# A change to a kernel

A Trainium2 kernel in raw Bass. Each change is traced through the code before it is run; then its result is given, and at the end why.

## The inputs

From the reference program:

~~~python
D_MODEL = 1024
BATCH = 1
SEQ = 512
DEPTH = 2
GLA_HEADS = 4
GLA_DK = 64
GLA_DV = 128
GLA_RANK = 16
GLA_TAU = 16.0
GLA_CHUNK = 64
DIFF_HEADS = 4
DIFF_DH = 64
DIFF_DV = 2 * DIFF_DH
Q_BLOCK = 128
A_QK = GLA_HEADS * GLA_DK
A_V = GLA_HEADS * GLA_DV
B_QK = DIFF_HEADS * 2 * DIFF_DH
B_V = DIFF_HEADS * DIFF_DV
EVEN_IN = 2 * A_QK + 2 * A_V + GLA_RANK + 2 * B_QK + B_V
EVEN_MIX = A_V + B_V
DIL_PATTERNS = ((128, 1), (512, 4), (2048, 16))
DIL_GROUPS = 3
DIL_HEADS = 4
DIL_DH = 128
ODD_IN = DIL_GROUPS * 3 * DIL_HEADS * DIL_DH
ODD_MIX = DIL_HEADS * DIL_DH
D_FF = 2816
CONV_W = 3
EPS = 1e-6
N_EVEN = (DEPTH + 1) // 2
N_ODD = DEPTH // 2
GRID_W = 64
CTX_LEN = 256
HEAD_DIM = 64
ATTN_WIDTH = D_MODEL // 2
N_Q_HEADS = ATTN_WIDTH // HEAD_DIM
N_KV_HEADS = 2
Q_GROUP = N_Q_HEADS // N_KV_HEADS
KV_WIDTH = N_KV_HEADS * HEAD_DIM
ATTN_SCALE = HEAD_DIM ** -0.5
ROPE_THETA = 10000.0
POOL_WINDOWS = (2, 4, 8, 16)
POOL_WIDTH = D_MODEL - ATTN_WIDTH
CHUNK = 128
N_MOD = 9
def setup_inputs(seed=0):
    out = dict(first_inputs(seed))
    for name, value in second_inputs(seed + 1).items():
        if name != "x":
            out[name + "_2"] = value
    return out
def setup_inputs(seed=0):
    import zlib
    import numpy as np
    out = dict(_drawn_inputs(seed))
    spreads = {}
    factors = {'norm_ffn': 2.999,
     'ev_b_a': 2.961,
     'ev_gla_gain': 6.311,
     'ev_dq_gain': 4.566,
     'ev_dk_gain': 4.969,
     'ev_lq1': 6.184,
     'ev_lk1': 8.0,
     'ev_diff_gain': 4.793,
     'od_q_gain': 8.0,
     'od_k_gain': 8.0,
     'ffn_conv_b': 6.192,
     'ctx_2': 8.0,
     'c_ctx_2': 4.253,
     'b_mod_2': 5.589,
     'norm_g_2': 3.245,
     'qk_norm_g_2': 8.0,
     'pool_scale_2': 8.0,
     'v_norm_g_2': 21.575,
     'b_sp_2': 31.081,
     'ev_lq2': 8.0,
     'ev_lk2': 8.0}
    for name, (base, spread) in spreads.items():
        noise = np.random.default_rng([zlib.crc32(name.encode()), seed]).standard_normal(out[name].shape)
        drawn = base * np.exp(spread * noise) if base else spread * noise
        out[name] = __import__('jax').numpy.asarray(drawn.astype(out[name].dtype))
    for name, factor in factors.items():
        out[name] = (out[name] * factor).astype(out[name].dtype)
    return out
~~~

## The kernel

This version passes the check below. Parts that the changes do not touch are left out, as marked.

~~~python
from contextlib import ExitStack
import numpy as np
import concourse.bass as bass
from concourse import mybir
F32 = mybir.dt.float32
F32R = mybir.dt.float32r
U32 = mybir.dt.uint32
ALU = mybir.AluOpType
ACT = mybir.ActivationFunctionType
AX_X = mybir.AxisListType.X
P = 128
D = 1024
DC = D // P
S = 512
TT = S // P
CTX = 256
FF = 2816
FC = FF // P
# ... lines 19 to 71 left out
SPLIT = {}
# ... lines 73 to 77 left out
    SPLIT[_name] = (_n, _k)
# ... lines 79 to 87 left out
NPAR = _n
# ... lines 89 to 94 left out
SM_MAX, SM_SUM = 8, 12
# ... lines 96 to 102 left out
def build(nc, stream, mod_stream, c_rows, params, xT, ctxT, keep, k_even, k_odd, k_a, w_a2, pool_w, w_spT, b_sp, out):
    def ts(i, n):
        return bass.ts(i, n)
    with ExitStack() as es:
# ... lines 107 to 111 left out
        h_hi = sb("h_hi", [P, DC, S], F32R)
# ... lines 113 to 116 left out
        stg = sb("stg", [P, 2, S])
# ... lines 118 to 120 left out
        par = sb("par", [P, NPAR])
# ... lines 122 to 125 left out
        ident_r = sb("ident_r", [P, P], F32R)
        causal_r = sb("causal_r", [P, P], F32R)
        small = sb("small", [P, 64])
        crow = sb("crow", [P, 2, D])
        mraw = sb("mraw", [P, 2, D])
        ident = kp[:, KC_IDENT:KC_IDENT + P]
# ... lines 132 to 147 left out
        stgh = stg[:].rearrange("p b (h n) -> p (b h) n", n=HS)
        (aq, ak, sag, bq, bk, av, bv, arT, wa2, ke, gt, decay, attm, gb, kk, kkT, gst) = scope([
            ("aq", [P, 2, S]), ("ak", [P, 2, S]), ("sag", [P, 4, S]), ("bq", [P, 4, S]), ("bk", [P, 4, S]),
            ("av", [P, TT, S]), ("bv", [P, TT, S]), ("arT", [16, S]), ("wa2", [16, 256]), ("ke", [P, NEVEN]),
            ("gt", [P, 4, S]), ("decay", [P, 2, 8]), ("attm", [P, 2, S]), ("gb", [P, 2, S]), ("kk", [P, 2, S]),
            ("kkT", [P, 2, S]), ("gst", [P, 2, 7, P])])
        _, *dtmp = scope([("below", [P, 24 * S + S + 256 + NEVEN + 4 * S + 16 + 2 * S]),
                          ("dP", [P, 2, 2 * S]), ("dW", [P, 2, S]), ("dWT", [P, 2, S])])
        oq, okk, ov, ko, ko_r, oP, oW, oWT, oo = scope([
            ("oq", [P, 6, S]), ("okk", [P, 6, S]), ("ov", [P, 3, TT, 256]), ("ko", [P, NODD]), ("ko_r", [P, NODD], F32R),
            ("oP", [P, 2, 768]), ("oW", [P, 2, 768]), ("oWT", [P, 2, 768]), ("oo", [P, 4, S])])
# ... lines 159 to 165 stand in the diff
            ("u", [P, 8, S]), ("vt", [P, TT, D]), ("wsp", [P, 8, P]), ("bsp", [P, 8, P]), ("sv", [P, 2, S]),
            ("vss", [P, 16])])
        pairs = [es.enter_context(nc.psum_tensor(f"banks{i}", [P, 2, 512], F32)) for i in range(4)]
        flat = [p_[:].rearrange("p b n -> p (b n)") for p_ in pairs]
        bank = [pairs[i // 2][:, i % 2, :] for i in range(8)]
        acc = [[bank[0], bank[1]], [bank[2], bank[3]]]
        aux = bank[4:8]
# ... lines 173 to 178 left out
        stg_ready = sem("stg_ready")
# ... lines 180 to 209 left out
        def att_sems(n):
            return {k: sem(f"{n}_{k}") for k in ("scores", "negmax", "probs", "weights", "turned", "copied", "mixed",
                                                 "taken")}
        def hn_sems(n):
            return {k: sem(f"{n}_{k}") for k in ("sq", "stat", "rstd", "out")}
        sem_diff, sem_odd, sem_a = att_sems("diff"), att_sems("odd"), att_sems("rope")
# ... lines 216 to 220 left out
            n += k
        gla = {k: sem(f"gla_{k}") for k in ("la", "abs", "b", "eb", "kk", "turned", "copied", "kv", "state", "att",
                                            "masked", "out", "taken", "lastdiff")}
        lam_sem = {k: sem(f"lam_{k}") for k in ("prod", "sum", "exp")}
        rope = {k: sem(f"rope_{k}") for k in ("rot", "done")}
        poolm = {k: sem(f"poolm_{k}") for k in ("diff", "mixed")}
# ... lines 227 to 233 stand in the diff
            r = NORM_ROUND[norm]
            if r is None:
                e.wait_ge(ctx_loaded if norm == "ctx0" else x_loaded[c], 16)
            else:
                e.wait_ge(x_written, written(r, c, first_half))
        def w_hi(s):
# ... lines 240 to 246 left out
        def norm_scale(norm, c):
            if norm in PLAIN:
                return par[:, PLAIN[norm] + c:PLAIN[norm] + c + 1]
# ... lines 250 to 261 left out
        def _(sp):
# ... lines 263 to 279 left out
            sp.wait_ge(stg_ready, SPLIT["conv1"][0] + 1)
# ... lines 281 to 287 left out
        def _(pe):
            mm = nc.tensor.matmul
# ... lines 290 to 306 left out
            def unit_ready(norm, u):
                pe.wait_ge(hi_done, SPLIT[norm][0] + u + 1)
                pe.wait_ge(lo_done, SPLIT[norm][0] + u + 1)
            def stat(norm, k):
# ... lines 311 to 315 left out
                mm(aux[0][:, a:b], mean_of[D], ss[:, a:b], start=True, stop=True).then_inc(stat_done, 1)
# ... lines 317 to 429 left out
            def attention(sems, n0, end, scores, nblocks, w_ap, mix):
                def score(n):
                    if n >= n0 + 2:
                        pe.wait_ge(sems["probs"], n - 1)
                    scores(n, acc[n % 2]).then_inc(sems["scores"], 1)
                def turn(n):
                    pe.wait_ge(sems["weights"], n + 1)
                    if n >= 1:
                        pe.wait_ge(sems["copied"], n)
                    for b in range(nblocks(n)):
                        last = nc.tensor.transpose(aux[b // 4][:, (b % 4) * P:(b % 4) * P + P],
                                                   w_ap[:, n % 2, b * P:(b + 1) * P], ident)
                    last.then_inc(sems["turned"], 1)
                def mixed(n):
                    pe.wait_ge(sems["copied"], n + 1)
                    mix(n).then_inc(sems["mixed"], 1)
                score(n0)
                score(n0 + 1)
                for n in range(n0, end):
                    if n + 2 < end:
                        score(n + 2)
                    turn(n)
                    if n > n0:
                        mixed(n - 1)
                mixed(end - 1)
            def masked(dst, lhsT, rhs, col, mask):
                mm(dst, lhsT, rhs, start=True, stop=False)
                w = mask.shape[1]
                return mm(dst[:, col:col + w], ident_r[:], mask, start=False, stop=True)
# ... lines 459 to 477 left out
            for p in range(2):
# ... lines 479 to 481 left out
                last.then_inc(gla["turned"], 1)
            pe.wait_ge(gla["copied"], 2)
# ... lines 484 to 493 left out
            def gla_att(hd):
                p, b = hd // 2, 64 * (hd % 2)
                if hd >= 2:
                    pe.wait_ge(gla["masked"], hd - 1)
                for t in range(TT):
                    tk = slice(t * P, (t + 1) * P)
                    last = mm(aux[hd % 2][:, tk], ak[b:b + 64, p, tk], aq[b:b + 64, p, tk], start=True, stop=True)
# ... lines 501 to 503 left out
            for hd in range(4):
# ... lines 505 to 507 left out
                pe.wait_ge(gla["masked"], hd + 1)
                if hd >= 2:
                    pe.wait_ge(gla["taken"], hd - 1)
                o = aux[2 + hd % 2]
                for t in range(TT):
                    tk = slice(t * P, (t + 1) * P)
                    last = mm(o[:, tk], av[:, t, hd * P:(hd + 1) * P], attm[:, hd % 2, tk], start=True, stop=False,
                              skip_group_check=True)
                    for n in (2 * t, 2 * t + 1):
                        if n:
                            last = mm(o[:, 64 * n:64 * n + 64], gst[b:b + 64, p, n - 1, :],
                                      aq[b:b + 64, p, 64 * n:64 * n + 64], start=False, stop=True,
                                      skip_group_check=True)
                last.then_inc(gla["out"], 1)
            head_stats("gla", range(4), 128)
            pe.wait_ge(lam_sem["prod"], 1)
            mm(aux[2][:, 0:2], ones, small[:, 0:2], start=True, stop=True).then_inc(lam_sem["sum"], 1)
            pe.wait_ge(hn["out"], HN["qk"][0] + 8)
# ... lines 526 to 533 stand in the diff
                if t == 0 and hd >= 2:
                    pe.wait_ge(sem_diff["taken"], hd - 1)
                for b in range(t + 1):
                    last = mm(aux[2 + hd % 2][:, t * P:(t + 1) * P], bv[:, b, hd * P:(hd + 1) * P],
                              dtmp[2][:, n % 2, b * P:(b + 1) * P], start=(b == 0), stop=(b == t))
                return last
            pe.wait_ge(masks_ready, 2)
            attention(sem_diff, 0, 16, diff_scores, lambda n: DIFF_U[n][1] + 1, dtmp[1], diff_mix)
            head_stats("diff", range(4), 128)
            halved("cffn0", h_hi, h_lo, DC, SPLIT["even"][0])
            ffn("conv0", S, lead=2)
            last_halved("conv0", "mix1")
            for ps in range(2):
                s = slab_of(f"odd_in{ps}")
                for i in range(6):
                    if ps or i >= 2:
                        slab_out(s + i, (s + i) % 2, h_hi, h_lo, DC, S)
                    if i:
                        head_stats(f"odd{ps}", [2 * i - 2, 2 * i - 1], 128)
                for g in range(3):
                    cls = [slice(t * P, (t + 1) * P) if g == 0 else slice(t, S, 4) for t in range(4)]
# ... lines 555 to 559 left out
                def odd_scores(n, dst):
                    hh, r = ODD_U[n % 8]
                    masked(dst[0], oq[:, hh, r:S:4], okk[:, hh, :], 0, ko_r[:, KO_NEAR + r * S:KO_NEAR + (r + 1) * S])
# ... lines 563 to 566 left out
                def odd_mix(n):
                    hh, r = ODD_U[n % 8]
                    if r == 0 and n // 4 >= 2:
                        pe.wait_ge(sem_odd["taken"], n // 4 - 1)
# ... lines 571 to 576 left out
                attention(sem_odd, 8 * ps, 8 * ps + 8, odd_scores, lambda n: 6, oW, odd_mix)
# ... lines 578 to 604 left out
            def rotate(i):
# ... lines 606 to 608 left out
                src = qa[:, i, :] if i < 4 else kall[:, CTX:]
                mm(aux[2 + i % 2][:], ka[:, KA_ROT:KA_ROT + P], src, start=True, stop=True).then_inc(rope["rot"], 1)
# ... lines 611 to 613 left out
            slab_out(s + 3, (s + 3) % 2, h_hi, h_lo, DC, S)
# ... lines 615 to 617 left out
            slab_out(s + 4, (s + 4) % 2, h_hi, h_lo, DC, S)
# ... lines 619 to 622 left out
            for kc in range(DC):
                pe.wait_ge(hc_hi_done, kc + 1)
                pe.wait_ge(hc_lo_done, kc + 1)
                three(acc[slot][0][:, 0:CTX], w_tile(whi, slot, kc, 0), w_tile(wlo, slot, kc, 0), hc_hi[:, kc, :],
                      hc_lo[:, kc, :], kc == 0, kc == 7)
            for i in range(2):
                o = acc[slot][1][:, P * i:P * i + P]
                for kc in range(DC):
                    a_h, a_l = hc_hi[:, kc, i * P:(i + 1) * P], hc_lo[:, kc, i * P:(i + 1) * P]
                    mm(o, a_h, w_tile(whi, slot, kc, 1), start=(kc == 0), stop=False)
                    mm(o, a_l, w_tile(whi, slot, kc, 1), start=False, stop=False)
                    last = mm(o, a_h, w_tile(wlo, slot, kc, 1), start=False, stop=(kc == 7))
            last.then_inc(slab_done, 1)
            head_stats("ctx", [0], 64, CTX)
# ... lines 637 to 663 stand in the diff
            ffn("ffn10", S, lead=2)
            last_halved("ffn10", "m11")
            s = slab_of("c_in")
            for i in range(2, 6):
                slab_tokens(s + i, (s + i) % 2, toks)
            for i in (6, 7):
                slab_out(s + i, (s + i) % 2, h_hi, h_lo, DC, S)
            pe.wait_ge(cmix["v"], TT)
            pe.wait_ge(stage_loaded, 112)
            for g in range(8):
                if g >= 2:
                    pe.wait_ge(cmix["sv"], g - 1)
                for t in range(TT):
                    last = mm(aux[2 + g % 2][:, t * P:(t + 1) * P], vt[:, t, g * P:(g + 1) * P], wsp[:, g, :],
                              start=True, stop=True)
                last.then_inc(cmix["mixed"], 1)
            halved("m12", h_hi, h_lo, DC, SPLIT["c"][0])
# ... lines 681 to 683 left out
        def _(act):
            step = [0]
            def link(ins):
                step[0] += 1
                ins.then_inc(act_step, 1)
                act.wait_ge(act_step, step[0])
            A = nc.scalar.activation
            def split_next(s, i2=0):
                if s + 2 < NSLAB:
                    act.wait_ge(raw_loaded[s % 2], 16 * ((s + 2) // 2 + 1) + 8 * i2)
                    act.wait_ge(slab_done, s + 1 + i2)
                    A(whi[:, s % 2, :], raw[:, s % 2, :], ACT.Copy).then_inc(whi_done, 1)
            def square(norm, k):
                c, a, b = SUMS[norm][k]
                x_ready(act, norm, c, first_half=(a == 0 and b == HS and norm in HALVED))
                if k == 0:
                    if STAT_AT[norm]:
                        act.wait_ge(stat_done, STAT_AT[norm])
                    dst = ss[:, a:b]
                else:
                    if k >= 3:
                        act.wait_ge(sum_done, SUM_AT[norm] + k - 2)
                    dst = sq[:, k % 2, a:b]
                A(dst, res[TOKENS[norm]][:, c, a:b], ACT.Square).then_inc(sq_ready, 1)
            def split_extra(s):
                act.wait_ge(raw_loaded[s % 2], 16 * (s // 2 + 1))
                A(w_hi(s), raw[:, s % 2, :], ACT.Copy).then_inc(whi_done, 1)
# ... lines 711 to 717 left out
            def inverse(name, k=0):
# ... lines 719 to 723 left out
                inv_rms(aux[0][:, a:b], r, r).then_inc(rstd_ready, 1)
            def unit_hi(norm, u):
                c, a, b = UNITS[norm][u]
                n = SPLIT[norm][0] + u
                act.wait_ge(stg_ready, n + 1)
                shift = norm_shift(norm, c)
                if shift is None:
                    A(h_hi[:, c, a:b], stgh[:, u % 4, :], ACT.Copy).then_inc(hi_done, 1)
                else:
                    A(h_hi[:, c, a:b], stgh[:, u % 4, :], ACT.Identity, bias=shift).then_inc(hi_done, 1)
# ... lines 734 to 761 left out
            def split_hi(n, dst, T=S):
                act.wait_ge(stg_ready, n + 1)
                A(dst, stg[:, n % 2, 0:T], ACT.Copy).then_inc(hi_done, 1)
# ... lines 765 to 768 left out
            def head_inverse(n, T=S):
# ... lines 770 to 773 left out
                inv_rms(aux[n % 2][:, 0:T], r, r).then_inc(hn["rstd"], 1)
# ... lines 775 to 802 left out
            def ffn(name, kind, T, layer, middle=None, early=None, each=None):
                s0, n0 = slab_of(name), SPLIT[name][0]
                def chunk(s, slot, c, i2, n, dst):
# ... lines 806 to 812 left out
                    if kind == "conv":
                        wc = PC["conv_w"] + layer * 3 * 2 * FC
                        bc = PC["conv_b"] + layer * 2 * FC
                        act.wait_ge(stg_ready, n - 1 + i2)
                        A(cg[:, b, 0:T], g, ACT.Identity, scale=par[:, bass.ds(wc + 2 * 2 * FC + c + i2, 1)],
                          bias=par[:, bass.ds(bc + c + i2, 1)]).then_inc(center_done, 1)
                        A(cv[:, b, 0:T], v, ACT.Identity, scale=par[:, bass.ds(wc + 2 * 2 * FC + FC + c + i2, 1)],
                          bias=par[:, bass.ds(bc + FC + c + i2, 1)]).then_inc(center_done, 1)
                    else:
                        act.wait_ge(stg_ready, n - 1 + i2)
# ... lines 823 to 829 left out
                    act.wait_ge(stg_ready, n + 1 + i2)
                    A(dst, stg[:, b, 0:T], ACT.Copy).then_inc(hi_done, 1)
# ... lines 832 to 867 left out
            def attention(sems, n0, end, width, ncomp, scale, p_ap, wt_ap):
                def expo(n):
                    act.wait_ge(sems["negmax"], n + 1)
                    if n >= n0 + 2:
                        act.wait_ge(sems["weights"], n - 1)
                    b = n % 2
                    for c in range(ncomp):
                        w = width(n)
                        last = A(p_ap[:, b, c * S:c * S + w], flat[b][:, c * S:c * S + w], ACT.Exp, scale=scale,
                                 bias=small[:, SM_MAX + 2 * b + c:SM_MAX + 2 * b + c + 1],
                                 accum_out=small[:, SM_SUM + 4 * b + c:SM_SUM + 4 * b + c + 1])
                    last.then_inc(sems["probs"], 1)
                def copy(n):
                    act.wait_ge(sems["turned"], n + 1)
                    if n >= 2:
                        act.wait_ge(sems["mixed"], n - 1)
                    w = width(n)
                    A(wt_ap[:, n % 2, 0:w], flat[2][:, 0:w], ACT.Copy).then_inc(sems["copied"], 1)
                expo(n0)
                for n in range(n0, end):
                    if n + 1 < end:
                        expo(n + 1)
                    copy(n)
# ... lines 891 to 896 left out
            act.dma_start(par[:], params).then_inc(par_loaded, 16)
# ... lines 898 to 901 left out
            for b in range(2):
                act.wait_ge(raw_loaded[b], 16)
                A(whi[:, b, :], raw[:, b, :], ACT.Copy).then_inc(whi_done, 1)
# ... lines 905 to 928 left out
            def gla_pair(p):
# ... lines 930 to 934 left out
                A(kk[:, p, :], gt[:, 1, :], ACT.Ln, bias=ones[:, 0:1]).then_inc(gla["abs"], 1)
# ... lines 936 to 941 left out
                A(gt[:, 3, :], gt[:, 2, :], ACT.Exp, scale=1.0 / 16).then_inc(gla["lastdiff"], 1)
            for i in range(4):
                s = slab_of("even_in", 9 + i)
                act.wait_ge(slab_done, s + 1)
                dst = (av, av, bv, bv)[i]
# ... lines 947 to 954 left out
            for p in range(2):
                act.wait_ge(gla["turned"], p + 1)
                A(kkT[:, p, :], aux[2 + p][:], ACT.Copy).then_inc(gla["copied"], 1)
            head_norm("gla", [gt[:, j, :] for j in range(4)], ready=lambda i: act.wait_ge(gla["taken"], i + 1))
# ... lines 959 to 961 left out
            A(small[:, 2:4], aux[2][:, 0:2], ACT.Exp).then_inc(lam_sem["exp"], 1)
            attention(sem_diff, 0, 16, lambda n: (DIFF_U[n][1] + 1) * P, 2, 0.125, dtmp[0], dtmp[2])
            head_norm("diff", [bq[:, j, :] for j in range(4)], ready=lambda i: act.wait_ge(sem_diff["taken"], i + 1))
# ... lines 965 to 972 left out
            for ps in range(2):
                nm = f"odd_in{ps}"
                if ps:
                    act.wait_ge(sem_odd["mixed"], 8)
# ... lines 977 to 988 left out
                attention(sem_odd, 8 * ps, 8 * ps + 8, lambda n: 768, 1, 128.0 ** -0.5, oP, oWT)
# ... lines 990 to 1010 left out
            def m00_units(k):
                for u in m00_units_at(k):
                    c, a, b = UNITS["m00"][u]
                    act.wait_ge(m00_y, u + 1)
                    A(h_hi[:, c, a:b], stgh[:, 1 + 2 * (u % 2), :], ACT.Identity, bias=norm_shift("m00", c))\
# ... lines 1016 to 1025 left out
            for i in range(2):
                take("a_in", i, qa[:, 2 * i, :])
                head_step("a", 2 * i, slab_of("a_in", i), [qa[:, 2 * i, :], qa[:, 2 * i + 1, :]])
            act.dma_start(wpool[:], pool_w.rearrange("g p n -> p g n")).then_inc(stage_loaded, 16)
            act.wait_ge(ctx_normed, 8)
            for c in range(4):
                A(hc_hi[:, c, :], cx[:, c, :], ACT.Copy).then_inc(hc_hi_done, 1)
            take("a_in", 2, kall[:, CTX:])
            head_step("a", 4, slab_of("a_in", 2), [kall[:, CTX:]])
            for c in range(4, 8):
                A(hc_hi[:, c, :], cx[:, c, :], ACT.Copy).then_inc(hc_hi_done, 1)
            take("a_in", 3, pp[:, 0, 8:8 + S])
            head_inverse(HN["a"][0] + 4)
            take("a_in", 4, pp[:, 2, 8:8 + S])
            act.wait_ge(slab_done, slab_of("ctx_kv") + 1)
            head_square(HN["ctx"][0], acc[slab_of("ctx_kv") % 2][0][:, 0:CTX], CTX)
            take("ctx_kv", 0, kall[:, 0:CTX], w=CTX)
# ... lines 1043 to 1051 stand in the diff
            ffn("ffn10", "swiglu", S, 0)
            halved("m11", ACT.Gelu_apprx_tanh)
            def c_u(i):
                s = slab_of("c_in", i if i < 2 else i + 4)
                act.wait_ge(slab_done, s + 1)
                for j in range(2):
                    A(u[:, 2 * i + j, :], acc[s % 2][j][:], ACT.Gelu_apprx_tanh)
# ... lines 1059 to 1063 left out
            for i in range(4):
                s = slab_of("c_in", 2 + i)
                act.wait_ge(slab_done, s + 1)
                for j in range(2):
                    A(vt[:, 2 * j:2 * j + 2, 256 * i:256 * i + 256],
                      acc[s % 2][j][:].rearrange("p (t n) -> p t n", n=256), ACT.Gelu_apprx_tanh)
# ... lines 1070 to 1072 left out
            for t in range(TT):
                A(sv[:].rearrange("p b n -> p (b n)"), vt[:, t, :], ACT.Square, accum_out=vss[:, t:t + 1])\
                    .then_inc(cmix["ss"], 1)
                act.wait_ge(cmix["ss"], t + 1)
            link(A(vss[:, 4:8], vss[:, 0:4], ACT.Ln, scale=1.0 / D, bias=par[:, PC["eps"]:PC["eps"] + 1]))
            A(vss[:, 8:12], vss[:, 4:8], ACT.Exp, scale=-0.5).then_inc(cmix["rs"], 1)
            act.wait_ge(cmix["rs"], 1)
            for t in range(2):
                A(vt[:, t, :], vt[:, t, :], ACT.Copy, scale=vss[:, 8 + t:9 + t]).then_inc(cmix["v"], 1)
# ... lines 1082 to 1089 left out
        def _(dve):
            V = nc.vector
            step = [0]
            def link(ins):
                step[0] += 1
                ins.then_inc(dve_step, 1)
                dve.wait_ge(dve_step, step[0])
# ... lines 1097 to 1103 left out
            def stg_free(n):
                if n >= 2:
                    dve.wait_ge(hi_done, n - 1)
                    dve.wait_ge(lo_done, n - 1)
# ... lines 1108 to 1117 left out
            def unit_y(norm, u):
# ... lines 1119 to 1126 left out
                V.scalar_tensor_tensor(out=stgh[:, u % 4, :], in0=res[TOKENS[norm]][:, c, a:b], scalar=norm_scale(norm, c),
                                       in1=rstd[:, RSTD_SLOT[norm], a:b], op0=ALU.mult, op1=ALU.mult)\
                    .then_inc(stg_ready, 1)
            def unit_lo(norm, u):
                c, a, b = UNITS[norm][u]
                dve.wait_ge(hi_done, SPLIT[norm][0] + u + 1)
# ... lines 1133 to 1145 left out
            def residual_half(s, r, gate, first_half, order):
# ... lines 1147 to 1151 left out
                for j in range(2):
# ... lines 1153 to 1157 left out
                    if gate is None:
                        ins = V.tensor_tensor(y, ps, y, ALU.add)
                    else:
                        ins = V.scalar_tensor_tensor(out=y, in0=ps, scalar=gates[:, gate, c:c + 1], in1=y, op0=ALU.mult,
# ... lines 1162 to 1198 left out
            def residual(s, r, T, gate):
                i = s[1]
                dve.wait_ge(slab_done, s[0] + i + 1)
                for j in range(2):
# ... lines 1203 to 1206 left out
                    if gate is None:
                        ins = V.tensor_tensor(y[:, c, :], ps, y[:, c, :], ALU.add)
                    else:
                        ins = V.scalar_tensor_tensor(out=y[:, c, :], in0=ps, scalar=gates[:, gate, c:c + 1],
# ... lines 1211 to 1230 left out
            def adapt(norms, halves):
                for n, ly, j, w in norms:
                    k = 72 * ly + 8 * (3 * j + 1)
                    g = par[:, PC["norm_g"] + 24 * ly + 8 * j:PC["norm_g"] + 24 * ly + 8 * j + 8]
                    V.scalar_tensor_tensor(out=modA[:, n, :], in0=modT[:, k:k + 8, w], scalar=1.0, in1=g, op0=ALU.add,
                                           op1=ALU.mult).then_inc(small_ready, 1)
# ... lines 1237 to 1242 left out
            def ffn(name, kind, T, layer, gate, middle=None, early=None, each=None):
                s0, n0 = slab_of(name), SPLIT[name][0]
                def chunk(s, slot, c, i2, n):
                    b = n % 2
                    g, v = acc[slot][0], acc[slot][1]
                    if kind == "conv":
                        wc = PC["conv_w"] + layer * 3 * 2 * FC
                        k0 = CONV_CH[name] + c
                        for h, (buf, ps) in enumerate(((cg, g), (cv, v))):
                            dve.wait_ge(center_done, 2 * k0 + h + 1 + 2 * i2)
                            for tap, sh in ((1, 1), (0, 2)):
                                if sh == 2:
                                    dve.wait_ge(tap_done, 4 * k0 + 2 * h + 1 + 4 * i2)
                                V.scalar_tensor_tensor(
                                    out=buf[:, b, sh:T], in0=ps[:, 0:T - sh],
                                    scalar=par[:, bass.ds(wc + tap * 2 * FC + h * FC + c + i2, 1)],
                                    in1=buf[:, b, sh:T], op0=ALU.mult, op1=ALU.add).then_inc(tap_done, 1)
# ... lines 1260 to 1267 left out
                    V.tensor_tensor(stg[:, b, 0:T], sg[:, b, 0:T], right, ALU.mult).then_inc(stg_ready, 1)
# ... lines 1269 to 1305 left out
            def head_out(name, i, src, gain, dst, T=S):
                n = HN[name][0] + i
                dve.wait_ge(hn["rstd"], n + 1)
                V.scalar_tensor_tensor(out=dst, in0=src, scalar=gain, in1=rstd[:, n % 2, 0:T], op0=ALU.mult,
                                       op1=ALU.mult).then_inc(hn["out"], 1)
# ... lines 1311 to 1313 left out
            def attention(sems, n0, end, ncomp, scale, p_ap, w_ap, nblocks, after):
                def negmax(n):
                    b = n % 2
                    dve.wait_ge(sems["scores"], n + 1)
                    if n >= n0 + 2:
                        dve.wait_ge(sems["probs"], n - 1)
                    if n >= 1:
                        dve.wait_ge(sems["negmax"], n)
                    if ncomp == 2:
                        w = nblocks(n) * P
                        link(V.tensor_reduce(small[:, 40:42], pairs[b][:, :, 0:w], AX_X, ALU.max))
                    else:
                        link(V.tensor_reduce(small[:, 40:41], flat[b][:, 0:768], AX_X, ALU.max))
                    V.tensor_scalar(small[:, SM_MAX + 2 * b:SM_MAX + 2 * b + ncomp], small[:, 40:40 + ncomp], -scale, None,
                                    ALU.mult).then_inc(sems["negmax"], 1)
                def weights(n):
                    b = n % 2
                    dve.wait_ge(sems["probs"], n + 1)
                    if n >= n0 + 2:
                        dve.wait_ge(sems["turned"], n - 1)
                    w = nblocks(n) * P
                    sums = small[:, SM_SUM + 4 * b:SM_SUM + 4 * b + ncomp]
                    if n >= 1:
                        dve.wait_ge(sems["weights"], n)
                    link(V.reciprocal(small[:, 44:44 + ncomp], sums))
                    if ncomp == 2:
                        link(V.tensor_tensor(small[:, 46:47], small[:, 45:46], small[:, 5:6], ALU.mult))
                        link(V.tensor_scalar(w_ap[:, b, 0:w], p_ap[:, b, 0:w], small[:, 44:45], None, ALU.mult))
                        V.scalar_tensor_tensor(out=w_ap[:, b, 0:w], in0=p_ap[:, b, S:S + w], scalar=small[:, 46:47],
                                               in1=w_ap[:, b, 0:w], op0=ALU.mult, op1=ALU.add)\
                            .then_inc(sems["weights"], 1)
                    else:
                        V.tensor_scalar(w_ap[:, b, 0:w], p_ap[:, b, 0:w], small[:, 44:45], None, ALU.mult)\
                            .then_inc(sems["weights"], 1)
                negmax(n0)
                for n in range(n0, end):
                    if n + 1 < end:
                        negmax(n + 1)
                    weights(n)
                    if n >= n0 + 2:
                        after(n - 2)
                after(end - 2)
                after(end - 1)
# ... lines 1357 to 1363 left out
            V.tensor_copy(ident_r[:], ident).then_inc(masks_ready, 1)
            V.tensor_copy(causal_r[:], causal).then_inc(masks_ready, 1)
# ... lines 1366 to 1393 left out
            def gla_pair(p):
# ... lines 1395 to 1407 left out
                V.tensor_tensor(kk[:, p, :], ak[:, p, :], gt[:, 3, :], ALU.mult).then_inc(gla["kk"], 1)
                V.scalar_tensor_tensor(out=aq[:, p, :], in0=aq[:, p, :], scalar=0.125, in1=gt[:, 0, :],
                                       op0=ALU.mult, op1=ALU.mult).then_inc(gla["eb"], 1)
                V.tensor_tensor(ak[:, p, :], ak[:, p, :], gt[:, 1, :], ALU.mult).then_inc(gla["eb"], 1)
            for i in range(4):
                s = slab_of("even_in", 9 + i)
                dve.wait_ge(slab_done, s + 1)
                dst = (av, av, bv, bv)[i]
# ... lines 1416 to 1426 left out
            for n in range(7):
# ... lines 1428 to 1430 left out
                for hd in range(4):
# ... lines 1432 to 1435 left out
                    else:
                        ins = V.scalar_tensor_tensor(out=gst[b:b + 64, p, n, :], in0=gst[b:b + 64, p, n - 1, :],
# ... lines 1438 to 1441 left out
            for hd in range(4):
# ... lines 1443 to 1448 left out
                last.then_inc(gla["masked"], 1)
                if hd >= 1:
                    dve.wait_ge(gla["out"], hd)
                    V.tensor_copy(gt[:, hd - 1, :], aux[2 + (hd - 1) % 2][:]).then_inc(gla["taken"], 1)
            dve.wait_ge(gla["out"], 4)
            V.tensor_copy(gt[:, 3, :], aux[3][:]).then_inc(gla["taken"], 1)
            dve.wait_ge(gla["taken"], 4)
# ... lines 1456 to 1459 left out
            for j in range(4):
                stg_free(n0 + j)
                V.tensor_tensor(stg[:, (n0 + j) % 2, :], gt[:, j, :], sag[:, j, :], ALU.mult).then_inc(stg_ready, 1)
# ... lines 1463 to 1465 left out
            def diff_after(n):
                hd, t = DIFF_U[n]
                if t == TT - 1:
                    dve.wait_ge(sem_diff["mixed"], n + 1)
                    V.tensor_copy(bq[:, hd, :], aux[2 + hd % 2][:]).then_inc(sem_diff["taken"], 1)
            attention(sem_diff, 0, 16, 2, 0.125, dtmp[0], dtmp[1], lambda n: DIFF_U[n][1] + 1, diff_after)
            dve.wait_ge(sem_diff["taken"], 4)
# ... lines 1473 to 1476 left out
            for j in range(4):
                free(j)
                V.tensor_copy(stg[:, (n0 + 4 + j) % 2, :], bq[:, j, :]).then_inc(stg_ready, 1)
# ... lines 1480 to 1482 left out
            for ps in range(2):
                nm = f"odd_in{ps}"
                if ps:
                    dve.wait_ge(sem_odd["mixed"], 8)
# ... lines 1487 to 1505 left out
                def odd_after(n):
                    hh, r = ODD_U[n % 8]
                    if r == 3:
                        dve.wait_ge(sem_odd["mixed"], n + 1)
                        V.tensor_copy(oo[:, n // 4, :].rearrange("p (n r) -> p r n", r=4),
                                      aux[2 + hh][:].rearrange("p (r n) -> p r n", r=4)).then_inc(sem_odd["taken"], 1)
                attention(sem_odd, 8 * ps, 8 * ps + 8, 1, 128.0 ** -0.5, oP, oW, lambda n: 6, odd_after)
            dve.wait_ge(sem_odd["taken"], 4)
            n0 = SPLIT["odd"][0]
            for j in range(4):
                stg_free(n0 + j)
                V.tensor_copy(stg[:, (n0 + j) % 2, :], oo[:, j, :]).then_inc(stg_ready, 1)
# ... lines 1518 to 1559 left out
            def rotary(i):
                t_ = qa[:, i, :] if i < 4 else kall[:, CTX:]
                dve.wait_ge(rope["rot"], i + 1)
                if i:
                    dve.wait_ge(rope["done"], i)
                link(V.tensor_tensor(rot[:, 0, :], aux[2 + i % 2][:], ka[:, KA_SIN:KA_SIN + S], ALU.mult))
                link(V.tensor_tensor(rot[:, 1, :], t_, ka[:, KA_COS:KA_COS + S], ALU.mult))
                V.tensor_tensor(t_, rot[:, 0, :], rot[:, 1, :], ALU.add).then_inc(rope["done"], 1)
            take("a_in", 0, qa[:, 1, :])
            take("a_in", 1, qa[:, 3, :])
# ... lines 1570 to 1574 left out
            for c in range(8):
# ... lines 1576 to 1578 left out
                if c == 3:
                    take("a_in", 2, vall[:, 2:6, :].rearrange("p t n -> p (t n)"))
# ... lines 1581 to 1584 left out
                rotary(i)
            take("a_in", 3, pp[:, 1, 8:8 + S])
            a_out(4)
            for i in range(2, 4):
                rotary(i)
            take("a_in", 4, pp[:, 3, 8:8 + S])
            rotary(4)
# ... lines 1592 to 1615 stand in the diff
            halved("m10", 3)
            ffn("ffn10", "swiglu", S, 0, 4, early=lambda: adapt([(7, 1, 2, 0)], [(6, 1, 2, 0)]))
            halved("m11", 4)
            for i in range(8):
                s = slab_of("c_in", i)
                dve.wait_ge(whi_done, s + 3)
                split_next(s)
                if i == 5:
                    dve.wait_ge(cmix["rs"], 1)
                    for t in range(2, TT):
                        V.tensor_scalar(vt[:, t, :], vt[:, t, :], vss[:, 8 + t:9 + t], None, ALU.mult)\
# ... lines 1627 to 1629 left out
            n0 = SPLIT["c"][0]
            for g in range(8):
                dve.wait_ge(cmix["mixed"], g + 1)
                src = aux[2 + g % 2][:].rearrange("p (t n) -> p t n", n=P)
                V.scalar_tensor_tensor(out=sv[:, g % 2, :].rearrange("p (t n) -> p t n", n=P), in0=src,
                                       scalar=par[:, vn + g:vn + g + 1],
                                       in1=bsp[:, g:g + 1, :].to_broadcast([P, TT, P]), op0=ALU.mult, op1=ALU.add)\
                    .then_inc(cmix["sv"], 1)
                dve.wait_ge(cmix["sv"], g + 1)
                stg_free(n0 + g)
                V.tensor_tensor(stg[:, (n0 + g) % 2, :], sv[:, g % 2, :], u[:, g, :], ALU.mult).then_inc(stg_ready, 1)
# ... lines 1641 to 1644 left out
        def _(pool):
# ... lines 1646 to 1648 left out
            def link(ins):
                step[0] += 1
                ins.then_inc(pool_step, 1)
                pool.wait_ge(pool_step, step[0])
# ... lines 1653 to 1721 left out
            for g, win in enumerate(POOL_WINDOWS):
                src, k, bufs = pp[:, g, :], 1, [pa, pb]
                while k < win:
                    dst = bufs[0][:]
# ... lines 1726 to 1731 left out
                G.tensor_tensor(pd[:, g, :], pd[:, g, :], pp[:, g, 8:8 + S], ALU.subtract).then_inc(poolm["diff"], 1)
# ... lines 1733 to 1757 left out
def wide(w, at, n):
    return [slab(w, [(at + 256 * i, at + 256 * i + 256)]) for i in range(n)]
def weight_stream(i):
# ... lines 1761 to 1764 left out
    s += wide(ev, 0, 2) + wide(ev, 1024, 2) + wide(ev, 1552, 2) + wide(ev, 2064, 2)
    s += wide(ev, 512, 2) + wide(ev, 2576, 2)
    s += wide(g["ev_w_out"][0], 0, 4)
    s += ffn_slabs(g["ffn_w_up"][0], g["ffn_w_down"][0])
    for ps in range(2):
        for grp in range(3):
            for q in range(2):
                s += wide(od, (grp * 3 + q) * 512 + 256 * ps, 1)
        for grp in range(3):
            s += wide(od, (grp * 3 + 2) * 512 + 256 * ps, 1)
    s += wide(g["od_w_out"][0], 0, 4)
    s += ffn_slabs(g["ffn_w_up"][1], g["ffn_w_down"][1])
    s += ffn_slabs(w13[0, 0], w2[0, 0])
    s += ffn_slabs(w13[0, 0], w2[0, 0])
    pair = [(64 * h, 64 * h + 64) for j in range(4) for h in (j, j + 4)]
# ... lines 1780 to 1786 stand in the diff
    s += wide(wc, 0, 2) + wide(wc, 1024, 4) + wide(wc, 512, 2) + wide(g["w_out_c_2"][0], 0, 4)
    s += ffn_slabs(w13[1, 1], w2[1, 1])
    assert len(s) == NSLAB
    return np.stack(s)
def modulation_stream(w_mod):
    w = np.asarray(w_mod).reshape(2, D, N_MOD * DC, P).transpose(0, 2, 3, 1)
    return np.ascontiguousarray(w).reshape(NBLOCK, P, D)
def parameter_table(i):
    g = {k: np.asarray(v) for k, v in i.items()}
    def both(a):
        return np.concatenate([a.reshape(-1), a.reshape(-1)])
    parts = {
# ... lines 1799 to 1803 left out
        "qkn": np.concatenate([both(g["qk_norm_g_2"][0, 0]), both(g["qk_norm_g_2"][0, 1])]),
# ... lines 1805 to 1813 left out
def constants():
# ... lines 1815 to 1835 left out
    rows, cols = (t // 64).astype(np.float32), (t % 64).astype(np.float32)
# ... lines 1837 to 1875 left out
~~~

## The check

Each version is built for the chip and then run in the instruction-level simulator with its race detector on. The run must end, and the outputs must be finite and agree with the reference within bounds. A version can fail by a data race, a semaphore race, a deadlock, NaN or inf, wrong values, a read of memory that it has not written, or a refusal by the build. The simulator fills memory that was never written with NaN and refuses most reads of bytes that still belong to an earlier tile.

## Change 1, to the kernel above

~~~diff
--- before.py
+++ after.py
@@ -159,7 +159,7 @@
         qa, kall, vall, pp, pa, pb, pd, ka, wpool, rot, aP, aW, aWT = scope([
             ("qa", [P, 4, S]), ("kall", [P, CTX + S]), ("vall", [P, 6, P]), ("pp", [P, 4, 16 + S]),
             ("pa", [P, 16 + S]), ("pb", [P, 16 + S]), ("pd", [P, 4, S]), ("ka", [P, NA]), ("wpool", [P, 4, P]),
-            ("rot", [P, 2, S]), ("aP", [P, 2, 768]), ("aW", [P, 2, 768]), ("aWT", [P, 2, 768])])
+            ("rot", [P, 2, S]), ("aP", [P, 2, 768]), ("aW", [P, 2, 768]), ("aWT", [P, 4, 768])])
         _, hc_hi, hc_lo = scope([("below_hc", [P, 26 * S + 224]), ("hc_hi", [P, DC, CTX], F32R),
                                  ("hc_lo", [P, DC, CTX], F32R)])
         u, vt, wsp, bsp, sv, vss = scope([
@@ -227,7 +227,7 @@
         cmix = {k: sem(f"cmix_{k}") for k in ("ss", "rs", "v", "mixed", "sv")}
         DIFF_U = [(hd, t) for hd in range(4) for t in range(TT)]
         ODD_U = [(hh, r) for hh in range(2) for r in range(4)]
-        A_U = [(hd, t) for hd in range(8) for t in range(TT)]
+        A_U = [(j + 4 * g, t) for j in range(4) for t in range(TT) for g in range(2)]
         def slab_of(name, i=0):
             return PLAN[name][0] + i
         def x_ready(e, norm, c, first_half=False):
@@ -526,8 +526,10 @@
             def diff_scores(n, dst):
                 hd, t = DIFF_U[n]
                 for c in range(2):
-                    last = masked(dst[c][:, 0:(t + 1) * P], bq[64 * c:64 * c + 64, hd, t * P:(t + 1) * P],
-                                  bk[64 * c:64 * c + 64, hd, 0:(t + 1) * P], t * P, causal_r[:])
+                    mm(dst[c][:, 0:(t + 1) * P], bq[64 * c:64 * c + 64, hd, t * P:(t + 1) * P],
+                       bk[64 * c:64 * c + 64, hd, 0:(t + 1) * P], start=True, stop=False)
+                for c in range(2):
+                    last = mm(dst[c][:, t * P:(t + 1) * P], ident_r[:], causal_r[:], start=False, stop=True)
                 return last
             def diff_mix(n):
                 hd, t = DIFF_U[n]
@@ -637,27 +639,51 @@
             projections_taken(pe, "ctx_kv")
             pe.wait_ge(rope["done"], 5)
             pe.wait_ge(hn["out"], HN["ctx"][0] + 1)
-            def a_scores(n, dst):
-                hd, t = A_U[n]
-                b = 64 * (hd // 4)
-                q = qa[b:b + 64, hd % 4, t * P:(t + 1) * P]
-                mm(dst[0][:], q, kall[b:b + 64, 0:512], start=True, stop=True)
-                return mm(dst[1][:, 0:256], q, kall[b:b + 64, 512:768], start=True, stop=True)
-            def a_mix(n):
-                hd, t = A_U[n]
-                b = 64 * (hd // 4)
-                if t == 0 and hd >= 2:
-                    pe.wait_ge(sem_a["taken"], hd - 1)
+            def a_scores(p):
+                if p:
+                    pe.wait_ge(sem_a["probs"], 2 * p)
+                hd, t = A_U[2 * p]
+                for dst, a, b in ((0, 0, 512), (1, 512, 768)):
+                    for g in range(2):
+                        h = slice(64 * g, 64 * g + 64)
+                        last = mm(acc[g][dst][:, 0:b - a], qa[h, hd, t * P:(t + 1) * P], kall[h, a:b], start=True,
+                                  stop=True)
+                        if dst:
+                            last.then_inc(sem_a["scores"], 1)
+            def a_turn(n):
+                pe.wait_ge(sem_a["weights"], n + 1)
+                if n:
+                    pe.wait_ge(sem_a["copied"], n)
+                for b in range(6):
+                    last = nc.tensor.transpose(aux[b // 4][:, (b % 4) * P:(b % 4) * P + P],
+                                               aW[:, n % 2, b * P:(b + 1) * P], ident)
+                last.then_inc(sem_a["turned"], 1)
+            def a_mix(p):
+                j, t = A_U[2 * p]
+                if t == 0 and j >= 2:
+                    pe.wait_ge(stg_ready, SPLIT["a"][0] + j - 1)
+                pe.wait_ge(sem_a["copied"], 2 * p + 2)
                 for k in range(6):
-                    last = mm(aux[2 + hd % 2][b:b + 64, t * P:(t + 1) * P], vall[:, k, b:b + 64],
-                              aWT[:, n % 2, k * P:(k + 1) * P], start=(k == 0), stop=(k == 5))
-                return last
-            attention(sem_a, 0, 32, a_scores, lambda n: 6, aW, a_mix)
-            for g in range(4):
+                    for g in range(2):
+                        last = mm(aux[2 + j % 2][64 * g:64 * g + 64, t * P:(t + 1) * P], vall[:, k, 64 * g:64 * g + 64],
+                                  aWT[:, (2 * p + g) % 4, k * P:(k + 1) * P], start=(k == 0), stop=(k == 5))
+                last.then_inc(sem_a["mixed"], 1)
+            def pool_mix(g):
                 pe.wait_ge(poolm["diff"], g + 1)
-                mm(acc[g // 2][g % 2][:], wpool[:, g, :], pd[:, g, :], start=True, stop=True)\
-                    .then_inc(poolm["mixed"], 1)
-            pe.wait_ge(stg_ready, SPLIT["a"][0] + 8)
+                pe.wait_ge(stg_ready, SPLIT["a"][0] + 3 + g)
+                mm(aux[2][:], wpool[:, g, :], pd[:, g, :], start=True, stop=True).then_inc(poolm["mixed"], 1)
+            a_scores(0)
+            for p in range(16):
+                if p < 15:
+                    a_scores(p + 1)
+                a_turn(2 * p)
+                if p:
+                    a_mix(p - 1)
+                if p >= 13:
+                    pool_mix(p - 13)
+                a_turn(2 * p + 1)
+            pool_mix(3)
+            a_mix(15)
             halved("m02", h_hi, h_lo, DC, SPLIT["a"][0])
             ffn("ffn01", S, lead=2)
             last_halved("ffn01", "m10")
@@ -1043,9 +1069,30 @@
             head_inverse(HN["ctx"][0], CTX)
             hn_count[0] += 1
             projections_taken(act, "ctx_kv")
-            attention(sem_a, 0, 32, lambda n: 768, 1, 0.125, aP, aWT)
-            for j in range(8):
-                split_hi(SPLIT["a"][0] + j, h_hi[:, j, :])
+            def a_exp(n):
+                act.wait_ge(sem_a["negmax"], n + 1)
+                if n >= 2:
+                    act.wait_ge(sem_a["weights"], n - 1)
+                b = n % 2
+                A(aP[:, b, :], flat[b][:, 0:768], ACT.Exp, scale=0.125, bias=small[:, SM_MAX + 2 * b:SM_MAX + 2 * b + 1],
+                  accum_out=small[:, SM_SUM + 4 * b:SM_SUM + 4 * b + 1]).then_inc(sem_a["probs"], 1)
+            def a_copy(n):
+                act.wait_ge(sem_a["turned"], n + 1)
+                if n >= 4:
+                    act.wait_ge(sem_a["mixed"], n // 2 - 1)
+                A(aWT[:, n % 4, :], flat[2][:, 0:768], ACT.Copy).then_inc(sem_a["copied"], 1)
+            n0 = SPLIT["a"][0]
+            a_exp(0)
+            for n in range(32):
+                if n < 31:
+                    a_exp(n + 1)
+                a_copy(n)
+                if n in (11, 19, 27):
+                    split_hi(n0 + n // 8 - 1, h_hi[:, n // 8 - 1, :])
+                if n in (29, 31):
+                    split_hi(n0 + n // 2 - 11, h_hi[:, n // 2 - 11, :])
+            for j in (5, 6, 7):
+                split_hi(n0 + j, h_hi[:, j, :])
             halved("m02", ACT.Silu)
             ffn("ffn01", "swiglu", S, 0)
             halved("m10", ACT.Silu)
@@ -1592,24 +1639,51 @@
             take("ctx_kv", 0, vall[:, 0:2, :].rearrange("p t n -> p (t n)"), w=CTX)
             head_out("ctx", 0, kall[:, 0:CTX], par[:, qn + 1:qn + 2], kall[:, 0:CTX], CTX)
             projections_taken(dve, "ctx_kv")
+            n0 = SPLIT["a"][0]
             def a_after(n):
-                hd, t = A_U[n]
-                if t == TT - 1:
-                    b = 64 * (hd // 4)
-                    dve.wait_ge(sem_a["mixed"], n + 1)
-                    V.tensor_copy(qa[b:b + 64, hd % 4, :], aux[2 + hd % 2][b:b + 64, :]).then_inc(sem_a["taken"], 1)
-            attention(sem_a, 0, 32, 1, 0.125, aP, aW, lambda n: 6, a_after)
-            dve.wait_ge(sem_a["taken"], 8)
-            n0 = SPLIT["a"][0]
-            for j in range(4):
-                stg_free(n0 + j)
-                V.tensor_copy(stg[:, (n0 + j) % 2, :], qa[:, j, :]).then_inc(stg_ready, 1)
-            for g in range(4):
+                j, t = A_U[n - 1]
+                if n % 8 == 0:
+                    dve.wait_ge(sem_a["mixed"], n // 2)
+                    u_ = j if j < 3 else 7
+                    stg_free(n0 + u_)
+                    V.tensor_copy(stg[:, (n0 + u_) % 2, :], aux[2 + j % 2][:]).then_inc(stg_ready, 1)
+            def pool_out(g):
                 dve.wait_ge(poolm["mixed"], g + 1)
-                stg_free(n0 + 4 + g)
+                stg_free(n0 + 3 + g)
                 pc = PC["pool_scale"] + g
-                V.tensor_scalar(stg[:, (n0 + 4 + g) % 2, :], acc[g // 2][g % 2][:], par[:, pc:pc + 1], None,
-                                ALU.mult).then_inc(stg_ready, 1)
+                V.tensor_scalar(stg[:, (n0 + 3 + g) % 2, :], aux[2][:], par[:, pc:pc + 1], None, ALU.mult)\
+                    .then_inc(stg_ready, 1)
+            def a_negmax(n):
+                b = n % 2
+                dve.wait_ge(sem_a["scores"], n + 1)
+                if n >= 2:
+                    dve.wait_ge(sem_a["probs"], n - 1)
+                if n >= 1:
+                    dve.wait_ge(sem_a["negmax"], n)
+                link(V.tensor_reduce(small[:, 40:41], flat[b][:, 0:768], AX_X, ALU.max))
+                V.tensor_scalar(small[:, SM_MAX + 2 * b:SM_MAX + 2 * b + 1], small[:, 40:41], -0.125, None,
+                                ALU.mult).then_inc(sem_a["negmax"], 1)
+            def a_weights(n):
+                b = n % 2
+                dve.wait_ge(sem_a["probs"], n + 1)
+                if n >= 2:
+                    dve.wait_ge(sem_a["turned"], n - 1)
+                if n >= 1:
+                    dve.wait_ge(sem_a["weights"], n)
+                link(V.reciprocal(small[:, 44:45], small[:, SM_SUM + 4 * b:SM_SUM + 4 * b + 1]))
+                V.tensor_scalar(aW[:, b, :], aP[:, b, :], small[:, 44:45], None, ALU.mult).then_inc(sem_a["weights"], 1)
+            a_negmax(0)
+            for n in range(32):
+                if n < 31:
+                    a_negmax(n + 1)
+                a_weights(n)
+                if n in (10, 18, 26):
+                    a_after(n // 8 * 8)
+                if n in (29, 31):
+                    pool_out(n // 2 - 14)
+            pool_out(2)
+            pool_out(3)
+            a_after(32)
             halved("m02", 2)
             ffn("ffn01", "swiglu", S, 0, 3,
                 early=lambda: adapt([(5, 1, 0, 0), (6, 1, 1, 0)], [(4, 1, 0, 0), (5, 1, 1, 0)]))
@@ -1780,7 +1854,8 @@
     s += [slab(wa, pair[0:4]), slab(wa, pair[4:8])] + wide(wa, 512, 1) + wide(wa, 768, 2)
     s += wide(wa, 512, 1)
     woa = g["w_out_a_2"][0]
-    s += wide(np.concatenate([woa[a:b] for a, b in pair] + [woa[512:]]), 0, 4)
+    rows = [woa[a:b] for a, b in pair]
+    s += wide(np.concatenate(rows[:6] + [woa[512:]] + rows[6:]), 0, 4)
     s += ffn_slabs(w13[0, 1], w2[0, 1])
     s += ffn_slabs(w13[1, 0], w2[1, 0])
     wc = g["w_in_c_2"][0]
~~~

### Trace

1. The diff, hunk by hunk.
- `aWT` grows from [P,2,768] to [P,4,768], 6144 more bytes per partition.
- `A_U` now pairs heads j and j+4 at n = 2p, 2p+1, with j = n//8.
- `diff_scores` issues both score matmuls, then both mask matmuls, on `acc` banks.
- PE block "a": new `a_scores`, `a_turn`, `a_mix`, `pool_mix`. It touches banks 0-7, `sem_a`, `poolm` and `stg_ready`, and drops the wait `stg_ready >= SPLIT["a"][0] + 8`.
- ACT block: `a_exp`, `a_copy` (slot n % 4), and `split_hi` calls moved into the loop.
- DVE block: `a_after`, `pool_out`, `a_negmax`, `a_weights`, with `stg` written straight from `aux[2]` and `aux[3]`.
- Host: the rows of `w_out_a` are reordered.

2. Space. The scope's total cannot be formed from the printed lines. Does the larger `aWT` reach `hc_hi`? `hc_hi` starts at a fixed offset, 26*512+224 = 13536 words. Any overlap needs `hc` to be dead before the first `a_copy`. `a_copy` waits on `turned`, which follows the ctx slab's matmuls in PE order. The DVE writes and ACT writes of `hc` precede those matmuls through `hc_hi_done` and `hc_lo_done`. The chain orders it.

3. `diff_scores`. `dst[0]` and `dst[1]` are separate banks, each with one `start=True` and then an accumulating mask matmul. The two score matmuls use rows 0-63 and 64-127 but write different banks. The Trainium skill, "TensorE: Matmul & The Clock Gate", states that matmuls start and end in program order, so the increment on `last` covers all four.

4. `a_scores(p)`. It writes `acc[g][0]` and `acc[g][1][:, 0:256]`, which is `flat[g][:, 0:768]`. Row tile g=0 writes banks 0 and 1, and g=1 writes banks 2 and 3, so no bank is shared between row tiles. Increments come in the order g=0, g=1, giving `scores` = 2p+1 and 2p+2, which match `a_negmax(n)` waiting for n+1. Overwriting waits for `probs >= 2p`, meaning exps 2p-2 and 2p-1 are done, and each exp had waited on its `negmax`. The overwrite is safe.

5. Is there a cycle at the start? The PE order is scores(0), scores(1), turn(0), turn(1), scores(2). scores(1) needs `probs >= 2`. ACT runs exp(0), exp(1), copy(0). exp(1) needs `negmax >= 2` only, and DVE runs negmax(0), negmax(1) before weights(0). Middle trip, p=5: scores(6) needs `probs >= 12`, which is exp(11). exp(11) needs `weights >= 10`, and weights(9) needs `turned >= 8`, already issued at p=3. exp(11) follows copy(9), which needs turn(9) from p=4. negmax(11) follows weights(9). All of these are reachable.

6. `aWT` slots. `a_copy(n)` waits for `mixed >= n//2 - 1`. For n=4 that is 1, so mix(0), the reader of slots 0 and 1, is done. For n=31 it is 14, so mix(13), the reader of slots 26%4=2 and 27%4=3, is done. mix(p-1) needs `copied >= 2p` and follows turn(2p), which waited for the same count.

7. `a_mix` accumulation. g=0 writes partitions 0-63 and g=1 writes 64-127 of one bank, interleaved, both with `start=(k == 0)`. The Trainium skill, "PSUM — Partial Sum Buffer", states that a first matmul clears bits only on the quadrants it writes, and that groups in different quadrants of one bank are independent. It also permits different column tiles in one bank. Both groups use all 128 rows, so they form one row tile.

8. `stg_ready` for unit order n0+0..7: j=0, 1, 2, pools 0-3, j=3. `a_after(8)` gives `A_U[7]` = (4,3), so `j` is 4, not 0, because n-1 is odd and holds head j+4. Run it with the real values:
- `a_after(8)`: j=4, `u_` = 7, source `aux[2]`.
- `a_after(16)`: `A_U[15]` = (5,3), `u_` = 7, source `aux[3]`.
- `a_after(24)`: j=6, `u_` = 7, source `aux[2]`.
- `a_after(32)`: j=7, `u_` = 7, source `aux[3]`.

The bank parity is right, but `u_` is 7 on all four calls.

9. Follow `a_after(8)`, reached on DVE at n=10 after weights(10). It first waits for `mixed >= 4`, which is mix(3), issued at p=4 and reachable. It then runs `stg_free(n0 + 7)`: `dve.wait_ge(hi_done, n - 1)` and `dve.wait_ge(lo_done, n - 1)` with n-1 = n0+6. What does `hi_done` hold here? `unit_ready` waits for `hi_done >= SPLIT[norm][0] + u + 1`, and `split_hi(n)` increments it once per unit, so the count after unit n is n+1. Before unit n0 it is at most n0. Reaching n0+6 needs the splits of units n0 to n0+5.

10. Who can raise it? ACT's first split in this stage is at n=11: `split_hi(n0 + 0, ...)`, which waits for `stg_ready >= n0 + 1`. In this stage `stg_ready` is incremented only by DVE's `a_after` and `pool_out`, and the first such increment is the copy behind the blocked `stg_free`. DVE waits for six splits, and the first split waits for DVE. ACT may stop even earlier. At n=11 it runs exp(12), which needs `negmax >= 13` and `weights >= 11`. DVE has issued negmax only up to n=11, so `negmax` is 12 and ACT stops at exp(12). PE stops at scores(7), which needs `probs >= 14` while `probs` is 12. The GpSimd lines that may raise `lo_done` are left out, but the `hi_done` wait alone blocks. The cycle holds on every schedule.

11. Is there a race before the stop? DVE's negmax(n) reads bank pair b while ACT's exp(n-1) reads the other pair, and exp(n) waits on negmax(n). turn(n) writes banks 4 and 5 after `copied >= n`. The first mix into `aux[2]` follows the wait `rope["done"] >= 5`, which covers the rotary reads. `small[:, 40:41]` and `small[:, 44:45]` are guarded by the `negmax >= n` and `weights >= n` waits. The sum slot is rewritten by exp(n) after `weights >= n - 1`. No race precedes the stop.

12. Places after the stop. `pool_mix(0)` waits for `stg_ready >= n0+3`, which covers the third copy out of `aux[2]`. The host order `rows[:6]`, pool rows, `rows[6:]` matches units 0-2, 3-6 and 7. With `u_` = 7 every copy would also go to the same `stg` half, which would give wrong values, but that point is never reached. The operands are legal: DVE reads one PSUM input, and GpSimd gains no PSUM access.

13. Weighing. Steps 8 to 10 give a certain wait cycle at the first `a_after`: DVE waits on `hi_done >= n0+6` while ACT's splits depend on DVE. A build refusal for the 6 KiB growth cannot be summed from the printed lines and is only possible. The forecast is a deadlock.

Verdict before the run: it deadlocks (chance of passing: 2 in 100).

### Result

The version deadlocked.

~~~text
DeadlockException: Deadlock detected!
simulate(): machine quiescent with 13 timeline(s) still parked — deadlock:
  Core 0: DVE waits for ACT, ACT waits for DVE.
  The program has branches, so an instruction said to be still to come may never run.
  Core 0: DVE is stuck at I-23501 (EventSemaphore, just before kernel.py:1649): hi_done (Sem108) is 188 and must be >= 194. ACT I-17680 (Activation, kernel.py:790) would add 1, but comes 4 instructions after I-17674, where ACT is stuck; 117 more instructions would add to it.
  Core 0: ACT is stuck at I-17674 (EventSemaphore, just before kernel.py:1077): rope_negmax (Sem163) is 12 and must be >= 13. DVE I-23508 (TensorScalarPtr, kernel.py:1664) would 
~~~

## Trying a fix

Steps 8 to 10 found this: `hi_done` stands at 188, which is `n0`, DVE needs 194, `n0 + 6`, and ACT lacks `rope_negmax` 13. A repair must give `a_after` the even entry, head `j`; `A_U[n - 2]` does, and no other printed index slips.

~~~diff
--- before.py
+++ after.py
@@ -1642,5 +1642,5 @@
             n0 = SPLIT["a"][0]
             def a_after(n):
-                j, t = A_U[n - 1]
+                j, t = A_U[n - 2]
                 if n % 8 == 0:
                     dve.wait_ge(sem_a["mixed"], n // 2)
~~~

The calls for 8, 16, 24 and 32 now give j = 0 to 3 and units 0, 1, 2 and 7, so the first `stg_free` needs only `hi_done >= n0 - 1`. Later waits, recounted: `pool_mix(1)` needs unit 3, written at n=29; `pool_mix(3)` needs unit 5; each split precedes the slot's reuse. The host rows match. The remaining risk is a left-out line still waiting for the removed `taken` or the old `mixed` counts, or the unprinted low splits; that seems small. Chance of passing: 88 in 100.

The patched version passed the check.

The run confirms that the staging chain now ends with right values and that no left-out wait blocked it, the risk the forecast named; the patched version was not run on a chip. The patch cures the fault: it alters one lookup, adds no wait and gives up no part of the change. The other hunks passed together, so none of them is proven alone. No second place to mend shows in the printed lines.

## Why change 1 failed

The rule comes from the code. `stg_free(n)` waits until the units up to n-2 are split, and `split_hi(n)` waits until `stg_ready` counts unit n. A unit can therefore be staged only after the units up to n-2 have been.

Before the change, DVE first copied the heads into `qa`, and only then staged units `n0 + j` and `n0 + 4 + g` in plain loop order. No unit number came from a lookup in `A_U`.

A chip would hang too (not run): the Trainium skill, "Debugging Trainium Hangs", names unsatisfiable semaphore waits as a cause of hangs.

The trace in hindsight. Step 8 decided it by evaluating the lookup at the real call values, and steps 9 and 10 gave the cycle, which the message confirms.

Step 10 is false in "PE stops at scores(7), which needs `probs >= 14`". PE stops earlier, at `a_turn(11)` in p=5, which needs `weights >= 12`; DVE stopped after `a_weights(10)`, at 11.

The runs settle the space doubt of steps 2 and 13: the larger `aWT` builds, and the patched version keeps it. Step 2 rested on left-out lines for the writer of `hc_lo`, and step 10 guessed that GpSimd may raise `lo_done`. The shared `stg` half of step 12 is absent from the patched version.

To carry over. When a change reorders an index table such as `A_U`, evaluate every lookup into it at the real call values, and carry the result into the semaphore counts derived from it to see whether the producer of that count can run first.
